# A change to a kernel

A Trainium2 kernel in Tile for eight cores. Each change is traced through the code before it is run; then its result is given, and at the end why.

## The inputs

From the reference program:

~~~python
D_MODEL = 1024
BATCH = 1
SEQ = 256
DEPTH = 2
CHUNK = 64
QBLK = 128
EPS = 1e-6
A_HEADS = 8
A_HEAD_DIM = 64
A_WIDTH = A_HEADS * A_HEAD_DIM
A_DECAY_LORA = 64
A_AAA_LORA = 64
A_GATE_LORA = 128
A_GN_EPS = 64e-5
A_DECAY_SCALE = 0.6065306597126334
A_SHIFT_COLS = 3 * A_WIDTH + A_DECAY_LORA + A_AAA_LORA + A_GATE_LORA
A_SPLIT_POINTS = (A_WIDTH, 2 * A_WIDTH, 3 * A_WIDTH, 3 * A_WIDTH + A_DECAY_LORA,
                  3 * A_WIDTH + A_DECAY_LORA + A_AAA_LORA)
B_HEADS = 8
B_HEAD_DIM = 64
B_WIDTH = B_HEADS * B_HEAD_DIM
C_HEADS = 4
C_QK_DIM = 64
C_V_DIM = 2 * C_QK_DIM
C_QK_COLS = C_HEADS * 2 * C_QK_DIM
C_WIDTH = C_HEADS * C_V_DIM
ROPE_THETA = 500000.0
C_ROT_DIMS = C_QK_DIM // 4
N_BRANCHES = 3
D_FF = 2816
CONV_WIDTH = 3
GROUP_POINTS = (A_SHIFT_COLS,
                A_SHIFT_COLS + 3 * B_WIDTH,
                A_SHIFT_COLS + 3 * B_WIDTH + 2 * C_QK_COLS + C_WIDTH)
IN_COLS = GROUP_POINTS[2] + N_BRANCHES * D_MODEL
def setup_float32(seed: int = 0) -> dict:
    key = jax.random.key(0)
    ks = iter(jax.random.split(key, 40))
    nrm = lambda shape, scale: scale * jax.random.normal(next(ks), shape, jnp.float32)
    L, D = DEPTH, D_MODEL
    return {
        'x': nrm((BATCH, SEQ, D), 1.0),
        'norm_mix_g': 1.0 + nrm((L, D), 0.02),
        'norm_ffn_g': 1.0 + nrm((L, D), 0.02),
        'w_in': nrm((L, D, IN_COLS), D ** -0.5),
        'rwkv_mu': jax.random.uniform(next(ks), (L, A_SHIFT_COLS), jnp.float32),
        'rwkv_w0': nrm((L, A_WIDTH), 0.5),
        'rwkv_w_up': nrm((L, A_DECAY_LORA, A_WIDTH), 0.5 * A_DECAY_LORA ** -0.5),
        'rwkv_a0': nrm((L, A_WIDTH), 0.5),
        'rwkv_a_up': nrm((L, A_AAA_LORA, A_WIDTH), 0.5 * A_AAA_LORA ** -0.5),
        'rwkv_g_up': nrm((L, A_GATE_LORA, A_WIDTH), A_GATE_LORA ** -0.5),
        'rwkv_k_k': 0.85 + nrm((L, A_WIDTH), 0.05),
        'rwkv_k_a': 1.0 + nrm((L, A_WIDTH), 0.05),
        'rwkv_r_k': nrm((L, A_HEADS, A_HEAD_DIM), 0.1),
        'rwkv_ln_w': 1.0 + nrm((L, A_WIDTH), 0.02),
        'rwkv_ln_b': nrm((L, A_WIDTH), 0.02),
        'diff_lambda': nrm((L, 4, C_QK_DIM), 0.1),
        'diff_subln_g': 1.0 + nrm((L, C_V_DIM), 0.02),
        'w_branch_a': nrm((L, A_WIDTH, D), A_WIDTH ** -0.5),
        'w_branch_b': nrm((L, B_WIDTH, D), B_WIDTH ** -0.5),
        'w_branch_c': nrm((L, C_WIDTH, D), C_WIDTH ** -0.5),
        'w_out': nrm((L, D, D), D ** -0.5),
        'ffn_w_up': nrm((L, D, 2 * D_FF), D ** -0.5),
        'ffn_conv_w': nrm((L, CONV_WIDTH, 2 * D_FF), CONV_WIDTH ** -0.5),
        'ffn_conv_b': nrm((L, 2 * D_FF), 0.02),
        'ffn_w_down': nrm((L, D_FF, D), D_FF ** -0.5),
        'norm_final_g': 1.0 + nrm((D,), 0.02),
    }
def setup_float32(seed=0):
    import zlib
    import numpy as np
    out = dict(_drawn_inputs(seed))
    spreads = {}
    factors = {'norm_ffn_g': 2.879,
     'rwkv_k_k': 8.0,
     'rwkv_ln_w': 7.148,
     'rwkv_ln_b': 6.401,
     'diff_lambda': 5.249,
     'diff_subln_g': 4.801,
     'ffn_conv_b': 2.954,
     'norm_final_g': 2.794}
    for name, (base, spread) in spreads.items():
        noise = np.random.default_rng([zlib.crc32(name.encode()), seed]).standard_normal(out[name].shape)
        drawn = base * np.exp(spread * noise) if base else spread * noise
        out[name] = __import__('jax').numpy.asarray(drawn.astype(out[name].dtype))
    for name, factor in factors.items():
        out[name] = (out[name] * factor).astype(out[name].dtype)
    return out
def setup_inputs():
    return {k: jnp.asarray(v).astype(jnp.bfloat16) for k, v in setup_float32(0).items()}
~~~

## The kernel

This version passes the check below. Parts that the changes do not touch are left out, as marked.

~~~python
import math
import numpy as np
import ml_dtypes
import concourse.bass as bass
from concourse import mybir
F32 = mybir.dt.float32
BF = mybir.dt.bfloat16
ACTF = mybir.ActivationFunctionType
ALU = mybir.AluOpType
AX = mybir.AxisListType
ALL = ("core_a", "core_b", "hbm")
L = 2
DBG = False
KAP = 0.6065306597126334 / 2.0
# ... lines 15 to 24 left out
def _consts():
    i = np.arange(128)
    eye = (i[:, None] == i[None, :]).astype(np.float32)
    ge = (i[:, None] >= i[None, :]).astype(np.float32)
# ... lines 29 to 31 left out
    mid = (i <= 63).astype(np.float32)[:, None]
    cum = np.concatenate([le - mid, lt - mid], axis=1)
    rope = np.zeros((128, 128), np.float32)
    for m in range(2):
        for d in range(8):
            rope[m * 64 + d + 8, m * 64 + d] = -1.0
            rope[m * 64 + d, m * 64 + d + 8] = 1.0
    inv = 500000.0 ** (-np.arange(0, 16, 2, dtype=np.float32) / 16.0)
    ang = np.arange(256, dtype=np.float32)[None, :] * inv[:, None].astype(np.float32)
    cs = np.ones((128, 256), np.float32)
    sn = np.zeros((128, 256), np.float32)
    for m in range(2):
# ... lines 44 to 50 stand in the diff
    c = 0
    for n, a in parts:
        off[n] = (c, a.shape[1])
        c += a.shape[1]
    tab = np.concatenate([a for _, a in parts], axis=1).astype(ml_dtypes.bfloat16)
    per = []
    for r in range(8):
        h = r % 2
        tq = h * 128 + i
        sk = np.arange(256)
        msk = np.where((sk[None, :] // 64) <= (tq[:, None] // 64), 0.0, NEG)
        per.append(np.concatenate([msk, cs[:, h * 128:h * 128 + 128], sn[:, h * 128:h * 128 + 128]], axis=1))
    per = np.stack(per).astype(ml_dtypes.bfloat16)
    return off, tab, per
def kernel(tc, ins, outs):
    nc = tc.nc
    from contextlib import ExitStack
    with ExitStack() as es:
        sb = es.enter_context(tc.sbuf_pool(name="sb", bufs=1))
        pp = es.enter_context(tc.psum_pool(name="pp", bufs=1))
        _body(tc, nc, ins, outs[0], sb, pp, es)
def _body(tc, nc, ins, out, sb, pp, es):
    V, S, G, T, SP = nc.vector, nc.scalar, nc.gpsimd, nc.tensor, nc.sync
    off, tab_np, per_np = _consts()
    tab_d = nc.inline_tensor(tab_np, name="ctab")
    per_d = nc.inline_tensor(per_np, name="cper")
# ... lines 77 to 83 stand in the diff
          "ra": 2, "rb": 2, "ro": 2}
    def sbt(shape, dt, name):
        cnt[0] += 1
        nb = int(np.prod(shape[1:])) * (4 if dt == F32 else 2)
        if name in ("xt", "xg0", "xsc", "of"):
            return sb.tile(shape, dt, name=f"{name}_{cnt[0]}", tag="big", bufs=3)
        if inlayer[0]:
            return sb.tile(shape, dt, name=f"{name}_{cnt[0]}", tag=name, bufs=NB.get(name, 1))
        return sb.tile(shape, dt, name=f"{name}_{cnt[0]}")
    BANKS = {"pj": 2, "pa": 2, "px": 2, "pb": 2}
    def ps(tag, shape=None, dt=F32):
        cnt[0] += 1
        shape = shape or [128, 256]
        full = [128, 512] if dt == F32 else [128, 1024]
        t = pp.tile(full, dt, name=f"{tag}_{cnt[0]}", tag=tag, bufs=BANKS[tag])
        n = int(np.prod(shape[1:]))
        v = t[0:shape[0], 0:n]
        if len(shape) == 3:
            v = v.rearrange("p (a b) -> p a b", a=shape[1])
        return v
    def mm(o, l, r, start, stop, **kw):
        T.matmul(o, lhsT=l, rhs=r, start=start, stop=stop, **kw)
    NT = tab_np.shape[1]
    eye = sbt([128, 128], BF, "eye")
# ... lines 108 to 110 left out
    per = sbt([128, 512], BF, "per")
    def C(n):
        o, w = off[n]
        return tab[:, o:o + w]
# ... lines 115 to 127 left out
        "gc": (1280, 128, 6912, 128),
    }
    class W:
        pass
    ws = []
# ... lines 133 to 139 stand in the diff
        w.up = sbt([128, 8, 704], BF, f"up{l}")
        w.dn = sbt([128, 3, 8, 128], BF, f"dn{l}")
        ws.append(w)
    FT = [(0, 128), (128, 128), (256, 96)]
    def load_win(l, names):
        src = ins["w_in"][l]
        for n in names:
            c, wd, base, mul = groups[n]
            if mul is None:
                sl = src[:, base:base + wd]
            elif mul == "c":
                sl = src[:, bass.ds(chead * 128 + base, wd)]
            else:
                sl = src[:, bass.ds(pid * mul + base, wd)]
            SP.dma_start(out=ws[l].win[:, :, c:c + wd], in_=sl.rearrange("(k p) c -> p k c", p=128))
# ... lines 155 to 163 stand in the diff
            SP.dma_start(out=ws[l].up[:, :, 352 * g:352 * g + 352],
                         in_=ins["ffn_w_up"][l][:, bass.ds(pid * 352 + 2816 * g, 352)].rearrange("(k p) c -> p k c", p=128))
    def load_dn(l):
        for t, (fo, fw) in enumerate(FT):
            SP.dma_start(out=ws[l].dn[0:fw, t, :, :],
                         in_=ins["ffn_w_down"][l].rearrange("(r q) c -> q r c", r=8)[fo:fo + fw])
# ... lines 170 to 179 stand in the diff
    SP.dma_start(out=eye[:], in_=tab_d[:, 0:128])
    for tb in range(2):
        SP.dma_start(out=xt[:, tb, :], in_=ins["x"][0, tb * 128:(tb + 1) * 128, :])
    Q = S
    Q.dma_start(out=prow[0:8, :], in_=ins["norm_mix_g"][0].rearrange("(k p) -> k p", p=128))
    for l in range(L):
        Q.dma_start(out=prow[14 + 2 * l:16 + 2 * l, :], in_=ins["rwkv_mu"][l, 1536:1792].rearrange("(w c) -> w c", w=2))
    G.dma_start(out=p64[:, 0:192].rearrange("l (g c) -> l g c", g=3),
                in_=ins["rwkv_mu"][:, 0:1536].rearrange("l (g c) -> l g c", g=3)[:, :, bass.ds(gpid * 64, 64)])
    G.dma_start(out=prow[8:9, :], in_=ins["norm_mix_g"][1:2, bass.ds(gpid * 128, 128)])
    for i, n in enumerate(("rwkv_a0", "rwkv_k_k", "rwkv_k_a")):
# ... lines 191 to 199 stand in the diff
    G.dma_start(out=gup[:], in_=ins["rwkv_g_up"][:, :, :].rearrange("l p c -> p l c"))
    G.dma_start(out=lnw[:].rearrange("p l c -> p (l c)"), in_=ins["rwkv_ln_w"][:, :].rearrange("l c -> (l c)").partition_broadcast(128))
    G.dma_start(out=lnb[:].rearrange("p l c -> p (l c)"), in_=ins["rwkv_ln_b"][:, :].rearrange("l c -> (l c)").partition_broadcast(128))
    G.dma_start(out=dlam[:].rearrange("p l a c -> p (l a c)"), in_=ins["diff_lambda"][:, :, :].rearrange("l a c -> (l a c)").partition_broadcast(128))
    G.dma_start(out=crow[0:6, :].rearrange("r (g c) -> r g c", g=2),
                in_=ins["ffn_conv_w"][:, :, :].rearrange("l j (g c) -> (l j) g c", g=2)[:, :, bass.ds(gpid * 352, 352)])
    G.dma_start(out=crow[6:8, :].rearrange("r (g c) -> r g c", g=2),
                in_=ins["ffn_conv_b"][:, :].rearrange("l (g c) -> l g c", g=2)[:, :, bass.ds(gpid * 352, 352)])
    SP.dma_start(out=tab[:], in_=tab_d[:, :])
    SP.dma_start(out=xsl[:], in_=ins["x"][0, :, bass.ds(pid * 128, 128)].rearrange("(b p) d -> p b d", p=128))
    load_win(0, ("qb", "kb", "vb", "cq", "ck", "cv"))
    SP.dma_start(out=per[:], in_=per_d[bass.ds(pid, 1), :, :].rearrange("o p c -> (o p) c"))
# ... lines 212 to 216 left out
    G.memset(mhalf[:], -0.5)
    onesf = sbt([128, 128], F32, "onesf")
    V.memset(onesf[:], 1.0)
    zb = sbt([128, 1], F32, "zb")
    mixbuf = [sbt([128, 257], BF, f"mixbuf{i}") for i in range(4)]
    for b in mixbuf:
        V.memset(b[:, 0:1], 0.0)
# ... lines 224 to 234 stand in the diff
        dests.append(exs[n][:])
    exs["F0"], exs["F1"] = exs["BC"], exs["M"]
    cc = es.enter_context(tc.collective(replica_groups=[list(range(8))], shared_outs=dests, sems=10 * L))
    semi = [0]
    def bcast(n, src, l):
# ... lines 240 to 242 left out
        inc = cc.remote_dma_broadcast_einops(dst, src, remote_sem=s, repeat="R p f -> S p R f")
        cc.wait_inc(s, inc, acquire=[dst])
        if DBG:
            d = nc.dram_tensor(f"dbg_ex{n}{l}", list(dst.shape), F32 if n[0] == "S" else BF)
# ... lines 247 to 251 left out
    ppr = ps("pa", [128, 8], BF)
# ... lines 253 to 258 left out
        S.activation(out=junk[:], in_=xt[:, tb, :], func=ACTF.Square, accum_out=ss0[:, tb:tb + 1])
    for k in range(8):
        p = ps(("px", "pb")[k % 2], [128, 256], BF)
# ... lines 262 to 269 left out
        V.tensor_scalar(out=ve[:], in0=ss, scalar1=1.0 / 1024.0, scalar2=1e-6, op0=ALU.mult, op1=ALU.add)
        vr = sbt([128, 2], F32, "vr0")
        G.tensor_tensor(out=vr[:], in0=ve[:], in1=mhalf[:], op=ALU.pow)
        return vr
    def bc_rs(vr, name):
# ... lines 275 to 277 left out
        p = ps("pb")
        mm(p, onesf[:], dgr[:].rearrange("p a b -> p (a b)"), True, True)
        rs = sbt([128, 256], F32, name)
# ... lines 281 to 284 left out
    rs = bc_rs(vr, "rs")
    inlayer[0] = False
    p64c = sbt([128, 12], F32, "p64c")
    pp2 = ps("pa", [128, 12], BF)
# ... lines 289 to 294 left out
    ppr2 = ps("pa", [128, 18], BF)
    tr_small(ppr2, prow[:, :], 18)
    V.tensor_copy(pcol[:, 8:18], ppr2[:, 8:18])
    vmu, a0, k_k, k_a, r_k = [(lambda i: (lambda l: p64c[0:64, i + l:i + l + 1]))(i) for i in (2, 4, 6, 8, 10)]
    der = sbt([64, 5, L], F32, "der")
    V.tensor_scalar(out=der[:, 0, :], in0=p64c[0:64, 6:8], scalar1=-1.0, scalar2=None, op0=ALU.mult)
    V.tensor_scalar(out=der[:, 1, :], in0=p64c[0:64, 6:8], scalar1=0.5, scalar2=None, op0=ALU.mult)
    V.tensor_scalar(out=der[:, 2, :], in0=p64c[0:64, 4:6], scalar1=0.5, scalar2=None, op0=ALU.mult)
    V.tensor_scalar(out=der[:, 3, :], in0=p64c[0:64, 8:10], scalar1=0.5, scalar2=None, op0=ALU.mult)
    V.tensor_scalar(out=der[:, 4, :], in0=p64c[0:64, 8:10], scalar1=-0.5, scalar2=1.0, op0=ALU.mult, op1=ALU.add)
    mus = sbt([128, L, 4, 2], F32, "mus")
    for l in range(L):
        V.tensor_copy(mus[:, l, 0, 0:1], pcol[:, 14 + 2 * l:15 + 2 * l])
        V.tensor_copy(mus[:, l, 3, 0:1], pcol[:, 15 + 2 * l:16 + 2 * l])
        V.tensor_copy(mus[:, l, 1, 0:1], p64c[:, l:l + 1])
        V.tensor_copy(mus[0:64, l, 2, 0:1], p64c[0:64, 2 + l:3 + l])
    for l in range(L):
        for i in (0, 1, 3):
# ... lines 313 to 326 stand in the diff
        xs = sbt([128, 256], F32, "xs")
        p = ps("pb", [128, 256], BF)
        for tb in range(2):
            T.transpose(p[:, tb * 128:(tb + 1) * 128], xsl[:, tb, :], eye[:])
        S.copy(xs[:], p)
        guh = sbt([128, L, 64], BF, "guh")
        G.tensor_scalar(out=guh[:], in0=gup[:], scalar1=0.5, scalar2=None, op0=ALU.mult)
        gfh = sbt([128, L], F32, "gfh")
        G.tensor_scalar(out=gfh[:], in0=pcol[:, 9:11], scalar1=0.5, scalar2=None, op0=ALU.mult)
        cw = sbt([128, 6, 8], F32, "cw")
        pc = ps("pb", [128, 6, 8], BF)
# ... lines 338 to 344 left out
        for l in range(L):
            linit = 0.8 - 0.6 * float(np.exp(-0.3 * l))
            pr = sbt([128, 2, 64], F32, "pr")
            G.tensor_tensor(out=pr[:], in0=dlam[:, l, 0:4:2, :], in1=dlam[:, l, 1:4:2, :], op=ALU.mult)
            sm = sbt([128, 2], F32, "sm")
            V.tensor_reduce(out=sm[:], in_=pr[:], axis=AX.X, op=ALU.add)
            ex = sbt([128, 2], F32, "ex")
            S.activation(out=ex[:], in_=sm[:], func=ACTF.Exp)
            lm = sbt([128, 1], F32, f"nlam{l}")
            V.tensor_tensor(out=lm[:], in0=ex[:, 1:2], in1=ex[:, 0:1], op=ALU.subtract)
            V.tensor_scalar(out=lm[:], in0=lm[:], scalar1=-linit, scalar2=None, op0=ALU.add)
            nlam.append(lm)
            sg = sbt([128, 1], F32, f"sg{l}")
# ... lines 358 to 363 stand in the diff
    for l in range(L):
        w = ws[l]
        def proj(c, wd, pt, rhs):
            for k in range(8):
                mm(pt, w.win[:, k, c:c + wd], rhs[:, k, :], k == 0, k == 7)
        if l > 0:
            pass
        def mixin(idx, c, n):
            pt = ps("pj", [n, 256])
# ... lines 373 to 410 stand in the diff
        fd0 = sbt([64, 1], F32, "fd0")
# ... lines 412 to 449 stand in the diff
            par = PAR[:, c, :, :].rearrange("p a t -> p (a t)")
            p1 = ps("pa")
# ... lines 452 to 514 stand in the diff
        V.tensor_copy(U1[:], X[1][:, 0:64])
        po = [ps("px", [128, 64]), ps("pa", [128, 64])]
        mm(po[0], LMK[0][:, 128:256], vt[:, 0, :], True, False)
        mm(po[0], LMB[0][:, 128:256], U0[:], False, True)
# ... lines 519 to 533 stand in the diff
        for c in range(2):
            mm(pg[:, c, 0:64], sgt[:, c * 128:(c + 1) * 128], guh[:, l, :], True, False)
            mm(pg[:, c, 0:64], C("ones"), guh[:, l, :], False, True)
            mm(pg[:, c, 64:65], rkk[:, c * 128:(c + 1) * 128], C("ones")[0:64, 0:1], True, True)
        gb_ = sbt([128, 2, 66], F32, "gb")
        S.copy(gb_[:, :, 0:65], pg[:, :, 0:65])
        w1 = sbt([128, 2, 64], F32, "w1")
        b1_ = sbt([128, 2, 64], F32, "b1")
        G.tensor_tensor(out=w1[:], in0=gb_[:, :, 0:64], in1=lnw[:, l, :].unsqueeze(1).to_broadcast([128, 2, 64]), op=ALU.mult)
        for c in range(2):
            V.scalar_tensor_tensor(out=b1_[:, c, :], in0=vt[:, c, :], scalar=gb_[:, c, 64:65], in1=lnb[:, l, :], op0=ALU.mult, op1=ALU.add)
        b2_ = sbt([128, 2, 64], F32, "b2")
        G.tensor_tensor(out=b2_[:], in0=b1_[:], in1=gb_[:, :, 0:64], op=ALU.mult)
# ... lines 547 to 552 left out
        V.tensor_scalar(out=ve[:], in0=mv[:, :, 1], scalar1=64e-5, scalar2=None, op0=ALU.add)
        vrg = sbt([128, 2], F32, "vr")
        G.tensor_tensor(out=vrg[:], in0=ve[:], in1=mhalf[:, 0:2], op=ALU.pow)
        y = sbt([128, 2, 64], BF, "y")
        t1 = sbt([128, 2, 64], F32, "t1")
        for c in range(2):
# ... lines 559 to 593 stand in the diff
            for k in range(8):
                mm(pvv, xsc[:, k, c * 128:(c + 1) * 128], w.win[:, k, 832:1024], k == 0, k == 7)
            S.copy(vbc[:, c, :], pvv)
        es_, sums = [], sbt([128, 2], F32, "sums")
        nm = sbt([128, 2], F32, "nm")
# ... lines 599 to 605 stand in the diff
            S.activation(out=e_[:], in_=pc_, func=ACTF.Exp, scale=0.125, bias=nm[:, m:m + 1], accum_out=sums[:, m:m + 1])
            es_.append(e_)
        rc = sbt([128, 1], F32, "rc")
# ... lines 609 to 614 stand in the diff
        for c in range(2):
            T.transpose(pat[:, c, :], At[:, c * 128:(c + 1) * 128], eye[:])
        ATs = sbt([128, 2, 128], BF, "ATs")
        S.copy(ATs[:], pat)
        poc = ps("pb", [128, 128])
# ... lines 620 to 623 left out
        S.activation(out=osq[:], in_=poc, func=ACTF.Square, scale=128.0 ** -0.5, accum_out=ms[:])
        s2 = sbt([128, 1], F32, "s2")
        V.scalar_tensor_tensor(out=s2[:], in0=sums[:, 0:1], scalar=1e-6, in1=sums[:, 0:1], op0=ALU.mult, op1=ALU.mult)
        V.tensor_tensor(out=s2[:], in0=s2[:], in1=ms[:], op=ALU.add)
        vsr = sbt([128, 1], F32, "vsr")
        G.tensor_tensor(out=vsr[:], in0=s2[:], in1=mhalf[:, 0:1], op=ALU.pow)
        oy = sbt([128, 128], BF, "oy")
        S.activation(out=oy[:], in_=poc, func=ACTF.Copy, scale=vsr[:])
        pyc = ps("pb", [128, 128], BF)
# ... lines 633 to 655 stand in the diff
        mm(pob[64:128, :], vbc[:, 1, 0:64], AB[:, 1, :], False, True)
        V.tensor_copy(payb[:, 128:256], pob)
        exBC = bcast("BC", payb[:], l)
        exA = bcast("A", payA[:], l)
        gts = []
        for gi in range(3):
            pgt = ps("pj")
            proj(1024 + gi * 128, 128, pgt, xsc)
            gt_ = sbt([128, 256], BF, "gt")
            S.activation(out=gt_[:], in_=pgt, func=ACTF.Tanh, scale=0.5)
            gts.append(gt_)
# ... lines 667 to 673 left out
        G.tensor_scalar(out=xsg[:], in0=xs[:], scalar1=pcol[:, 9 + l:10 + l], scalar2=None, op0=ALU.mult)
        pmC = ps("px")
        for h in range(4):
            mm(pmC.rearrange("p (a t) -> p a t", a=2), w.wc[:, h, :], exBC[:, 2 * h:2 * h + 2, 0:128], h == 0, h == 3)
        mC = sbt([128, 256], F32, "mC")
        V.scalar_tensor_tensor(out=mC[:], in0=gts[2][:], scalar=1.0, in1=pmC, op0=ALU.add, op1=ALU.mult)
        mB = sbt([128, 256], F32, "mB")
        for i in range(2):
            pmB = ps("pb", [128, 128])
            for h in range(8):
# ... lines 684 to 703 stand in the diff
            sqs = sbt([128, 256], BF, "sqs")
            S.activation(out=sqs[:], in_=xsv, func=ACTF.Square)
            pst = ps("pb", [128, 2])
            for tb in range(2):
                mm(pst[:, tb:tb + 1], sqs[:, tb * 128:(tb + 1) * 128], C("ones")[:, 0:1], True, True)
# ... lines 709 to 712 left out
            V.tensor_reduce(out=ss[:], in_=st_[:].rearrange("p r t -> p t r"), axis=AX.X, op=ALU.add)
            return make_rs(ss[:])
        vr1 = stats(xs1[:], "S1")
        rs1 = bc_rs(vr1, "rs")
        gn = pcol[:, 8:9] if l + 1 < L else pcol[:, 11:12]
# ... lines 718 to 737 stand in the diff
                V.tensor_tensor(out=ub[0:fw, 2:258], in0=pu[0:fw, :], in1=rs1[0:fw, :], op=ALU.mult)
            pcv = []
            for gi in range(2):
                ub = ubuf[gi * 3 + t]
                pc2 = ps("pa")
# ... lines 743 to 746 left out
            S.activation(out=sl_[0:fw, :], in_=pcv[0][0:fw, :], func=ACTF.Silu, bias=cw[0:fw, t, 6 + l:7 + l])
            act = sbt([128, 256], BF, f"act{t}")
            V.scalar_tensor_tensor(out=act[0:fw, :], in0=pcv[1][0:fw, :], scalar=cw[0:fw, 3 + t, 6 + l:7 + l], in1=sl_[0:fw, :],
                                   op0=ALU.add, op1=ALU.mult)
# ... lines 751 to 759 stand in the diff
        if l + 1 < L:
# ... lines 761 to 775 stand in the diff
            load_dn(l + 1)
    of = sbt([128, 2, 1024], BF, "of")
    for tb in range(2):
        p = ps("pa", [128, 8, 128], BF)
        for k in range(8):
            T.transpose(p[:, k, :], x2[:, k, tb * 128:(tb + 1) * 128], eye[:])
        V.tensor_scalar(out=of[:, tb, 0:512], in0=p.rearrange("p a b -> p (a b)")[:, 0:512], scalar1=vr[:, tb:tb + 1], scalar2=None, op0=ALU.mult)
        S.activation(out=of[:, tb, 512:1024], in_=p.rearrange("p a b -> p (a b)")[:, 512:1024], func=ACTF.Copy, scale=vr[:, tb:tb + 1])
        SP.dma_start(out=out[0, tb * 128:(tb + 1) * 128, :], in_=of[:, tb, :])
~~~

## The check

Each version is built for the chip and then run in the instruction-level simulator with its race detector on. The run must end, and the outputs must be finite and agree with the reference within bounds. A version can fail by a data race, a semaphore race, a deadlock, NaN or inf, wrong values, a read of memory that it has not written, or a refusal by the build. The simulator fills memory that was never written with NaN and refuses most reads of bytes that still belong to an earlier tile. Tile gives a tile its slot at its first write; tiles of one tag take their slots in the order in which the code first writes them, while other ready work may be reordered; a deadlock over slots is found when the kernel is built.

## Change 1, to the kernel above

~~~diff
--- before.py
+++ after.py
@@ -44,7 +44,7 @@
         for b in range(2):
             cs[m * 64 + b * 8:m * 64 + b * 8 + 8] = np.cos(ang)
             sn[m * 64 + b * 8:m * 64 + b * 8 + 8] = np.sin(ang)
-    parts = [("eye", eye), ("ones", np.ones((128, 128), np.float32)), ("ntri", -ge), ("nones", -np.ones((128, 128), np.float32)),
+    parts = [("eye", eye), ("ones", np.ones((128, 128), np.float32)), ("ntri", -8.0 * ge), ("nones", -8.0 * np.ones((128, 128), np.float32)),
              ("cum", cum), ("negb", np.concatenate([NEG * (1.0 - lt), NEG * (1.0 - lt), np.zeros((128, 128), np.float32)], axis=1)), ("rope", rope), ("cos", cs), ("sin", sn),
              ("mar", np.concatenate([lt, le], axis=1)), ("ml", gt)]
     off = {}
@@ -77,7 +77,7 @@
     pid = SP.partition_id()
     gpid = G.partition_id()
     chead = pid // 2
-    vhalf = V.partition_id() % 2
+    thalf = T.partition_id() % 2
     cnt = [0]
     inlayer = [False]
     NB = {"nq": 4, "xb": 4, "lc": 2, "LMB": 2, "LMK": 2, "gt": 3, "e": 2, "sl": 2, "xs": 2, "xsg": 2, "stp": 2, "dgr": 1,
@@ -133,7 +133,7 @@
     for l in range(L):
         w = W()
         w.win = sbt([128, 8, 1408], BF, f"win{l}")
-        w.wa = sbt([64, 8, 128], BF, f"wa{l}")
+        w.wa = sbt([128, 8, 128], BF, f"wa{l}")
         w.wb = sbt([128, 8, 128], BF, f"wb{l}")
         w.wc = sbt([128, 4, 128], BF, f"wc{l}")
         w.wo = sbt([128, 8, 128], BF, f"wo{l}")
@@ -155,9 +155,9 @@
     def load_br(l):
         w = ws[l]
         SP.dma_start(out=w.wc[:], in_=ins["w_branch_c"][l].rearrange("(h p) c -> p h c", p=128))
-        for i in range(2):
-            SP.dma_start(out=w.wb[64 * i:64 * i + 64, :, :], in_=ins["w_branch_b"][l].rearrange("(h p) c -> p h c", p=64))
-        SP.dma_start(out=w.wa[:], in_=ins["w_branch_a"][l].rearrange("(h p) c -> p h c", p=64))
+        for n, t in (("w_branch_b", w.wb), ("w_branch_a", w.wa)):
+            for i in range(2):
+                SP.dma_start(out=t[64 * i:64 * i + 64, :, :], in_=ins[n][l].rearrange("(h p) c -> p h c", p=64))
         SP.dma_start(out=w.wo[:], in_=ins["w_out"][l].rearrange("(h p) c -> p h c", p=128))
     def load_up(l):
         for g in range(2):
@@ -170,10 +170,10 @@
     prow = sbt([18, 128], BF, "prow")
     p64 = sbt([2, 448], BF, "p64")
     crow = sbt([8, 704], BF, "crow")
-    wup = sbt([64, L, 64], BF, "wup")
+    wup = sbt([128, L, 64], BF, "wup")
+    V.memset(wup[:], 0.0)
     aup = sbt([128, L, 64], BF, "aup")
     gup = sbt([128, L, 64], BF, "gup")
-    w0r = sbt([1, L, 64], BF, "w0r")
     lnw = sbt([128, L, 64], BF, "lnw")
     lnb = sbt([128, L, 64], BF, "lnb")
     dlam = sbt([128, L, 4, 64], BF, "dlam")
@@ -191,9 +191,9 @@
         Q.dma_start(out=p64[:, 192 + 64 * i:256 + 64 * i], in_=ins[n][:, :])
     Q.dma_start(out=p64[:, 384:448], in_=ins["rwkv_r_k"][:, 0, :])
     load_win(0, ("dd", "k", "r", "v"))
-    Q.dma_start(out=wup[:], in_=ins["rwkv_w_up"][:, :, :].rearrange("l p c -> p l c"))
+    Q.dma_start(out=wup[0:64, :, :], in_=ins["rwkv_w_up"][:, :, :].rearrange("l p c -> p l c"))
     Q.dma_start(out=aup[64:128, :, :], in_=ins["rwkv_a_up"][:, :, :].rearrange("l p c -> p l c"))
-    Q.dma_start(out=w0r[:], in_=ins["rwkv_w0"][:, :].rearrange("(o l) c -> o l c", o=1))
+    Q.dma_start(out=wup[64:65, :, :], in_=ins["rwkv_w0"][:, :].rearrange("(o l) c -> o l c", o=1))
     Q.dma_start(out=prow[9:11, :], in_=ins["norm_ffn_g"][:, :])
     Q.dma_start(out=prow[11:12, :], in_=ins["norm_final_g"][:].rearrange("(o c) -> o c", o=1))
     Q.dma_start(out=prow[12:14, :], in_=ins["diff_subln_g"][:, :])
@@ -224,11 +224,19 @@
     ubuf = [sbt([128, 258], BF, f"ubuf{i}") for i in range(6)]
     for b in ubuf:
         G.memset(b[:, 0:2], 0.0)
+    padded = {}
+    for n, shp in (("PAR", [128, 2, 2, 128]), ("PB", [128, 256]), ("PK", [128, 256]), ("kq", [128, 256]), ("tdw", [128, 256]),
+                   ("ZT", [128, 128]), ("kBp", [128, 256]), ("qr2", [128, 2, 128]), ("th", [128, 2, 128]), ("aum", [128, L, 2, 128])):
+        padded[n] = sbt(shp, BF, n)
+        (V if n in ("tdw", "th", "aum", "PB", "PAR") else G).memset(padded[n][:], 0.0)
+    V.memset(padded["tdw"][64:65, :], 1.0)
+    fst = sbt([128, 1], F32, "fst")
+    V.memset(fst[:], 0.0)
     vtz = sbt([128, 2, 128], BF, "vtz")
     V.memset(vtz[:], 0.0)
     exs = {}
     dests = []
-    for n, shp, dt in (("BC", [128, 8, 256], BF), ("A", [64, 8, 256], BF), ("M", [128, 8, 256], BF), ("X1", [128, 8, 256], BF),
+    for n, shp, dt in (("BC", [128, 8, 256], BF), ("A", [128, 8, 128], BF), ("M", [128, 8, 256], BF), ("X1", [128, 8, 256], BF),
                        ("S1", [128, 8, 2], F32), ("F2", [96, 8, 256], BF),
                        ("X2", [128, 8, 256], BF), ("S2", [128, 8, 2], F32)):
         exs[n] = sbt(shp, dt, f"ex{n}")
@@ -313,14 +321,16 @@
             V.tensor_scalar(out=mus[:, l, i, 1:2], in0=mus[:, l, i, 0:1], scalar1=-1.0, scalar2=1.0, op0=ALU.mult, op1=ALU.add)
         V.tensor_scalar(out=mus[0:64, l, 2, 1:2], in0=mus[0:64, l, 2, 0:1], scalar1=-1.0, scalar2=1.0, op0=ALU.mult, op1=ALU.add)
     md = [sbt([128, 4, 2, 128], BF, f"md{l}") for l in range(L)]
-    aum = sbt([128, L, 2, 64], BF, "aum")
+    aum = padded["aum"]
+    for l in range(L):
+        (V if l == 0 else G).memset(md[l][64:128, 2, :, :], 0.0)
     def build_md(l, E):
         for i in range(4):
-            n = 64 if i in (0, 2) else 128
+            n = 64 if i == 2 else 128
             for j in range(2):
                 E.tensor_scalar(out=md[l][0:n, i, j, 0:n], in0=eye[0:n, 0:n], scalar1=mus[0:n, l, i, j:j + 1], scalar2=None, op0=ALU.mult)
                 if i == 0:
-                    E.tensor_scalar(out=aum[64:128, l, j, :], in0=aup[64:128, l, :], scalar1=mus[64:128, l, 0, j:j + 1], scalar2=None,
+                    E.tensor_scalar(out=aum[64:128, l, j, 0:64], in0=aup[64:128, l, :], scalar1=mus[64:128, l, 0, j:j + 1], scalar2=None,
                                     op0=ALU.mult)
     build_md(0, V)
     def late_setup():
@@ -358,6 +368,13 @@
             V.tensor_scalar(out=sg[:], in0=pcol[:, 12 + l:13 + l], scalar1=1.0 - linit, scalar2=None, op0=ALU.mult)
             subgs.append(sg)
         return xs, guh, gfh, cw, nlam, subgs
+    def warm(n, src):
+        p = ps("pj")
+        for _ in range(n):
+            mm(p, eye[:], src, True, True)
+    dact = sbt([128, 2], F32, "dact")
+    def preload(func, src):
+        S.activation(out=dact[0:64, 0:1], in_=src[0:64], func=func)
     inlayer[0] = True
     xall = xg0
     late = None
@@ -373,38 +390,36 @@
             proj(c, n, pt, xall)
             V.tensor_tensor(out=mixbuf[idx][0:n, 1:257], in0=pt, in1=rs[0:n, :], op=ALU.mult)
             return mixbuf[idx]
-        def mixmm(o, idx, n, b):
-            mm(o, md[l][0:n, idx, 0, 0:n], b[0:n, 0:256], True, False)
-            mm(o, md[l][0:n, idx, 1, 0:n], b[0:n, 1:257], False, True)
+        def mixmm(o, idx, b):
+            mm(o, md[l][:, idx, 0, :], b[:, 0:256], True, False)
+            mm(o, md[l][:, idx, 1, :], b[:, 1:257], False, True)
+        PAR, PB, PK, kq, tdw, ZT, th = [padded[n] for n in ("PAR", "PB", "PK", "kq", "tdw", "ZT", "th")]
         b0 = mixin(0, 128, 128)
-        pdw = ps("pa", [64, 256])
-        mixmm(pdw, 0, 64, b0)
-        paa = ps("pa", [64, 256])
+        pdw = ps("pa")
+        mixmm(pdw, 0, b0)
+        paa = ps("pa")
         for j in range(2):
-            mm(paa, aum[64:128, l, j, :], b0[64:128, j:j + 256], j == 0, j == 1)
-        tdw = sbt([64, 256], BF, "tdw")
-        S.activation(out=tdw[:], in_=pdw, func=ACTF.Tanh)
+            mm(paa, aum[:, l, j, :], b0[:, j:j + 256], j == 0, j == 1)
+        S.activation(out=tdw[0:64, :], in_=pdw[0:64, :], func=ACTF.Tanh)
         pz = ps("pa", [128, 2, 64])
-        mm(pz, C("ones")[0:1, :], w0r[0:1, l, :].unsqueeze(1).to_broadcast([1, 2, 64]), True, True)
-        for c in range(2):
-            mm(pz[:, c, :], tdw[:, c * 128:(c + 1) * 128], wup[:, l, :], False, True, skip_group_check=True)
-        th = sbt([128, 2, 64], BF, "th")
-        S.activation(out=th[:], in_=pz, func=ACTF.Tanh, scale=0.5)
-        pcum = ps("px", [64, 2, 256])
-        mm(pcum, C("ones")[:, 0:64], C("cum").unsqueeze(1).to_broadcast([128, 2, 256]), True, True)
-        for c in range(2):
-            mm(pcum[:, c, :], th[:, c, :], C("cum"), False, True, skip_group_check=True)
+        for c in range(2):
+            mm(pz[:, c, :], tdw[:, c * 128:(c + 1) * 128], wup[:, l, :], True, True)
+        S.activation(out=th[:, :, 0:64], in_=pz, func=ACTF.Tanh, scale=0.5)
+        pcum_ = ps("px", [128, 2, 256])
+        mm(pcum_, C("ones"), C("cum").unsqueeze(1).to_broadcast([128, 2, 256]), True, True)
+        for c in range(2):
+            mm(pcum_[:, c, :], th[:, c, :], C("cum"), False, True, skip_group_check=True)
+        pcum = pcum_[0:64]
         b1 = mixin(1, 0, 128)
-        pk = ps("px", [128, 256])
-        mixmm(pk, 1, 128, b1)
+        pk = ps("px")
+        mixmm(pk, 1, b1)
         tha = sbt([64, 256], BF, "tha")
-        S.activation(out=tha[:], in_=paa, func=ACTF.Tanh, scale=0.5, bias=der[:, 2, l:l + 1])
+        S.activation(out=tha[:], in_=paa[0:64, :], func=ACTF.Tanh, scale=0.5, bias=der[:, 2, l:l + 1])
         E1 = sbt([64, 256], BF, "E1")
         E1i = sbt([64, 256], BF, "E1i")
         E2 = sbt([64, 256], BF, "E2")
         v2 = lambda t: t.rearrange("p (c t) -> p c t", c=2)
-        kq = sbt([64, 256], BF, "kq")
-        S.activation(out=kq[:], in_=pk[0:64, :], func=ACTF.Square, scale=k_k(l))
+        S.activation(out=kq[0:64, :], in_=pk[0:64, :], func=ACTF.Square, scale=k_k(l))
         S.activation(out=v2(E1i[:]), in_=pcum[:, :, 0:128], func=ACTF.Exp, scale=KAP)
         S.activation(out=v2(E2[:]), in_=pcum[:, :, 128:256], func=ACTF.Exp, scale=-KAP)
         S.activation(out=v2(E1[:]), in_=pcum[:, :, 0:128], func=ACTF.Exp, scale=-KAP)
@@ -412,38 +427,22 @@
         S.copy(fd0[:], pcum[:, 0, 127:128])
         pn = ps("pa", [128, 2])
         for c in range(2):
-            mm(pn[:, c:c + 1], kq[:, c * 128:(c + 1) * 128], C("ones")[0:64, 0:1], True, True)
+            mm(pn[:, c:c + 1], kq[:, c * 128:(c + 1) * 128], C("ones")[:, 0:1], True, True)
         n2r = sbt([128, 2], F32, "n2r")
         V.tensor_scalar(out=n2r[:], in0=pn, scalar1=1e-24, scalar2=None, op0=ALU.max)
         V.reciprocal(n2r[:], n2r[:])
-        PAR = sbt([64, 2, 2, 128], BF, "PAR")
-        PB = sbt([64, 256], BF, "PB")
-        PK = sbt([64, 256], BF, "PK")
         a1 = sbt([64, 256], BF, "a1")
         V.tensor_scalar(out=a1[:], in0=tha[:], scalar1=der[:, 1, l:l + 1], scalar2=der[:, 1, l:l + 1], op0=ALU.mult, op1=ALU.add)
         ab = sbt([64, 256], BF, "ab")
         V.tensor_tensor(out=ab[:], in0=pk[0:64, :], in1=a1[:], op=ALU.mult)
-        V.tensor_tensor(out=PB[:], in0=ab[:], in1=E1i[:], op=ALU.mult)
-        V.scalar_tensor_tensor(out=PAR[:, :, 0, :], in0=v2(pk[0:64, :]), scalar=der[:, 0, l:l + 1], in1=v2(E2[:]), op0=ALU.mult, op1=ALU.mult)
-        V.tensor_tensor(out=PAR[:, :, 1, :], in0=v2(pk[64:128, :]), in1=v2(E1[:]), op=ALU.mult)
         km = sbt([64, 256], BF, "km")
         V.tensor_scalar(out=km[:], in0=tha[:], scalar1=der[:, 3, l:l + 1], scalar2=der[:, 4, l:l + 1], op0=ALU.mult, op1=ALU.add)
         kp = sbt([64, 256], BF, "kp")
         V.tensor_tensor(out=kp[:], in0=pk[0:64, :], in1=km[:], op=ALU.mult)
-        V.tensor_tensor(out=PK[:], in0=kp[:], in1=E1i[:], op=ALU.mult)
-        b2 = mixin(2, 384, 64)
-        pv = ps("pb", [128, 2, 64])
-        for c in range(2):
-            for j in range(2):
-                mm(pv[:, c, :], b2[0:64, c * 128 + j:c * 128 + j + 128], md[l][0:64, 2, j, 0:64], j == 0, j == 1)
-        vt = vtz[:, :, 0:64]
-        S.copy(vt, pv)
-        fd = sbt([64, 1], F32, "fd")
-        V.tensor_tensor(out=fd[:], in0=pcum[:, 1, 128:129], in1=fd0[:], op=ALU.subtract)
-        fst = sbt([64, 1], F32, "fst")
-        S.activation(out=fst[:], in_=fd[:], func=ACTF.Exp, scale=KAP)
-        rkk = sbt([64, 256], BF, "rkk")
-        V.scalar_tensor_tensor(out=rkk[:], in0=pk[64:128, :], scalar=r_k(l), in1=kp[:], op0=ALU.mult, op1=ALU.mult)
+        V.tensor_tensor(out=PB[0:64, :], in0=ab[:], in1=E1i[:], op=ALU.mult)
+        V.scalar_tensor_tensor(out=PAR[0:64, :, 0, :], in0=v2(pk[0:64, :]), scalar=der[:, 0, l:l + 1], in1=v2(E2[:]), op0=ALU.mult, op1=ALU.mult)
+        V.tensor_tensor(out=PAR[0:64, :, 1, :], in0=v2(pk[64:128, :]), in1=v2(E1[:]), op=ALU.mult)
+        V.tensor_tensor(out=PK[0:64, :], in0=kp[:], in1=E1i[:], op=ALU.mult)
         P, Pt, LMK, LMB, X = [None] * 2, [None] * 2, [None] * 2, [None] * 2, [None] * 2
         for c in range(2):
             cs = slice(c * 128, (c + 1) * 128)
@@ -452,63 +451,83 @@
             mm(p1, PB[:, cs], par, True, True)
             LMB[c] = sbt([128, 256], BF, "LMB")
             V.scalar_tensor_tensor(out=LMB[c][:], in0=p1, scalar=n2r[:, c:c + 1], in1=C("mar"), op0=ALU.mult, op1=ALU.mult)
-        for c in range(2):
-            plc = ps("pa", [128, 128], BF)
-            T.transpose(plc, LMB[c][:, 0:128], eye[:])
+        plc = ps("pb", [128, 2, 128], BF)
+        for c in range(2):
+            T.transpose(plc[:, c, :], LMB[c][:, 0:128], eye[:])
             lc = sbt([128, 128], BF, "lc")
-            (V.tensor_copy if c == 0 else S.copy)(lc[:], plc)
+            (V.tensor_copy if c == 0 else S.copy)(lc[:], plc[:, c, :])
             P[c] = lc[:]
             Pt[c] = LMB[c][:, 0:128]
+        def square(i, c):
+            pq = ps("pa", [128, 2, 128])
+            mm(pq[:, 1, :], P[c], Pt[c], True, True)
+            if i < 5:
+                mm(pq[:, 0, :], Pt[c], P[c], True, True)
+            return pq
+        pqs = [square(0, c) for c in range(2)]
+        b2 = mixin(2, 384, 128)
+        pv = ps("pb", [128, 2, 64])
+        for c in range(2):
+            for j in range(2):
+                mm(pv[:, c, :], b2[:, c * 128 + j:c * 128 + j + 128], md[l][:, 2, j, 0:64], j == 0, j == 1)
+        vt = vtz[:, :, 0:64]
+        S.copy(vt, pv)
+        p2 = ps("pb", [128, 2, 256])
         for c in range(2):
             cs = slice(c * 128, (c + 1) * 128)
             par = PAR[:, c, :, :].rearrange("p a t -> p (a t)")
-            p2 = ps("pa")
-            mm(p2, PK[:, cs], par, True, True)
+            mm(p2[:, c, :], PK[:, cs], par, True, True)
             LMK[c] = sbt([128, 256], BF, "LMK")
-            V.tensor_tensor(out=LMK[c][:], in0=p2, in1=C("mar"), op=ALU.mult)
+            V.tensor_tensor(out=LMK[c][:], in0=p2[:, c, :], in1=C("mar"), op=ALU.mult)
+        rkk = sbt([64, 256], BF, "rkk")
+        V.scalar_tensor_tensor(out=rkk[:], in0=pk[64:128, :], scalar=r_k(l), in1=kp[:], op0=ALU.mult, op1=ALU.mult)
+        fd = sbt([64, 1], F32, "fd")
+        V.tensor_tensor(out=fd[:], in0=pcum[:, 1, 128:129], in1=fd0[:], op=ALU.subtract)
+        S.activation(out=fst[0:64, :], in_=fd[:], func=ACTF.Exp, scale=KAP)
         n_ = [64, 128]
         for c in range(2):
             X[c] = ps("px", [128, n_[c]])
             mm(X[c], LMK[c][:, 0:128], vtz[:, c, 0:n_[c]], True, True)
             if c == 1:
-                mm(X[c][:, 64:128], PAR[:, 1, 0, :], eye[0:64, 0:64], False, True, skip_group_check=True)
-        pbt = ps("pb", [128, 2, 64], BF)
-        T.transpose(pbt[:, 0, :], PB[:, 0:128], eye[0:64, 0:64])
-        T.transpose(pbt[:, 1, :], PK[:, 0:128], eye[0:64, 0:64])
-        bt = sbt([128, 2, 64], BF, "bt")
+                mm(X[c][:, 64:128], PAR[:, 1, 0, :], eye[:, 0:64], False, True, skip_group_check=True)
+        pbt = ps("pb", [128, 2, 128], BF)
+        T.transpose(pbt[:, 0, :], PB[:, 0:128], eye[:])
+        T.transpose(pbt[:, 1, :], PK[:, 0:128], eye[:])
+        bt = sbt([128, 2, 128], BF, "bt")
         S.activation(out=bt[:, 0, :], in_=pbt[:, 0, :], func=ACTF.Copy, scale=n2r[:, 0:1])
         S.copy(bt[:, 1, :], pbt[:, 1, :])
-        ZT = None
         for i in range(7):
+            nP, nPt = [None] * 2, [None] * 2
             for c in range(2):
                 if i < 6:
-                    pq = ps("pa", [128, 2, 128])
-                    mm(pq[:, 1, :], P[c], Pt[c], True, True)
-                    if i < 5:
-                        mm(pq[:, 0, :], Pt[c], P[c], True, True)
-                xb = sbt([128, n_[c]], BF, "xb")
-                (V.tensor_copy if c == 0 else S.copy)(xb[:], X[c])
-                mm(X[c], Pt[c], xb[:], False, True, skip_group_check=True)
-                if i == 6 and c == 1:
-                    pzt = ps("pa", [64, 128])
-                    mm(pzt, xb[:, 64:128], eye[:], True, False)
-                    mm(pzt, xb[:, 64:128], Pt[c], False, True)
-                    ZT = sbt([64, 128], BF, "ZT")
-                    S.copy(ZT[:], pzt)
-                if i < 6:
+                    pq = pqs[c]
                     nq = sbt([128, 2, 128], BF, "nq")
                     ev = V.tensor_copy if c == 0 else S.copy
                     if i < 5:
                         ev(nq[:], pq)
                     else:
                         ev(nq[:, 1, :], pq[:, 1, :])
-                    P[c], Pt[c] = nq[:, 0, :], nq[:, 1, :]
+                    nP[c], nPt[c] = nq[:, 0, :], nq[:, 1, :]
+            oP, oPt = P, Pt
+            if i < 6:
+                P, Pt = nP, nPt
+                if i < 5:
+                    pqs = [square(i + 1, c) for c in range(2)]
+            for c in range(2):
+                xb = sbt([128, n_[c]], BF, "xb")
+                (V.tensor_copy if c == 0 else S.copy)(xb[:], X[c])
+                mm(X[c], oPt[c], xb[:], False, True, skip_group_check=True)
+                if i == 6 and c == 1:
+                    pzt = ps("pa", [128, 128])
+                    mm(pzt, xb[:], eye[:], True, False)
+                    mm(pzt, xb[:], oPt[c], False, True)
+                    S.copy(ZT[0:64, :], pzt[64:128, :])
         U0 = sbt([128, 64], BF, "U0")
         V.tensor_copy(U0[:], X[0])
-        pS = ps("pa", [64, 64])
+        pS = ps("pa", [128, 64])
         mm(pS, bt[:, 1, :], vt[:, 0, :], True, False)
         mm(pS, bt[:, 0, :], U0[:], False, True)
-        S0 = sbt([64, 64], BF, "S0")
+        S0 = sbt([128, 64], BF, "S0")
         V.tensor_scalar(out=S0[:], in0=pS, scalar1=fst[:], scalar2=None, op0=ALU.mult)
         mm(X[1][:, 0:64], ZT[:], S0[:], False, True, skip_group_check=True)
         U1 = sbt([128, 64], BF, "U1")
@@ -519,15 +538,21 @@
         mm(po[1], LMK[1][:, 128:256], vt[:, 1, :], True, False)
         mm(po[1], PAR[:, 1, 1, :], S0[:], False, False)
         mm(po[1], LMB[1][:, 128:256], U1[:], False, True)
-        V.tensor_scalar(out=zb[:], in0=U1[:, 0:1], scalar1=0.0, scalar2=None, op0=ALU.mult)
         if late is None:
             inlayer[0] = False
             late = late_setup()
             xs, guh, gfh, cw, nlam, subgs = late
             inlayer[0] = True
-        b3 = mixin(3, 256, 128)
+        xsc = sbt([128, 8, 256], BF, "xsc")
+        for k in range(8):
+            E = V if k in (1, 3, 5) else G
+            E.tensor_tensor(out=xsc[:, k, :], in0=xall[:, k, :], in1=rs[:], op=ALU.mult)
+        b3 = mixbuf[3]
+        pt3 = ps("pj")
+        proj(256, 128, pt3, xsc)
+        S.copy(b3[:, 1:257], pt3)
         pdg = ps("pb")
-        mixmm(pdg, 3, 128, b3)
+        mixmm(pdg, 3, b3)
         sgt = sbt([128, 256], BF, "sgt")
         S.activation(out=sgt[:], in_=pdg, func=ACTF.Tanh, scale=0.5)
         pg = ps("pb", [128, 2, 66])
@@ -559,35 +584,35 @@
             V.scalar_tensor_tensor(out=t1[:, c, :], in0=po[c], scalar=mv[:, c, 0:1], in1=w1[:, c, :], op0=ALU.subtract, op1=ALU.mult)
         for c in range(2):
             V.scalar_tensor_tensor(out=y[:, c, :], in0=t1[:, c, :], scalar=vrg[:, c:c + 1], in1=b2_[:, c, :], op0=ALU.mult, op1=ALU.add)
-        py = ps("pa", [64, 256], BF)
-        for c in range(2):
-            T.transpose(py[:, c * 128:(c + 1) * 128], y[:, c, :], eye[:])
-        payA = sbt([64, 256], BF, "payA")
+        py = ps("pa", [128, 128], BF)
+        T.transpose(py, y[:].rearrange("p c v -> p (c v)"), eye[:])
+        payA = sbt([128, 128], BF, "payA")
         V.tensor_copy(payA[:], py)
-        xsc = sbt([128, 8, 256], BF, "xsc")
-        for k in range(8):
-            E = V if k in (1, 3, 5) else G
-            E.tensor_tensor(out=xsc[:, k, :], in0=xall[:, k, :], in1=rs[:], op=ALU.mult)
         pck = ps("pj")
         proj(704, 128, pck, xsc)
         ck = sbt([128, 256], BF, "ck")
         S.copy(ck[:], pck)
-        pcq = ps("pj")
-        proj(576, 128, pcq, xsc)
+        pcq = ps("pj", [128, 128])
+        for k in range(8):
+            mm(pcq, w.win[:, k, 576:704], xsc[:, k, bass.ds(thalf * 128, 128)], k == 0, k == 7)
         cqs = sbt([128, 128], BF, "cqs")
-        V.tensor_copy(cqs[:], pcq[:, bass.ds(vhalf * 128, 128)])
-        def rope(src, cosap, sinap, n):
+        S.copy(cqs[:], pcq)
+        def rope(src, cosap, sinap, n, split=None):
             pr_ = ps("pb", [128, n])
             mm(pr_, C("rope"), src, True, True)
             a_ = sbt([128, n], BF, "ra")
             G.tensor_tensor(out=a_[:], in0=src, in1=cosap, op=ALU.mult)
             b_ = sbt([128, n], BF, "rb")
             V.tensor_tensor(out=b_[:], in0=pr_, in1=sinap, op=ALU.mult)
+            if split is not None:
+                for m in range(2):
+                    V.tensor_tensor(out=split[m * 64:(m + 1) * 64, m, :], in0=a_[m * 64:(m + 1) * 64, :], in1=b_[m * 64:(m + 1) * 64, :], op=ALU.add)
+                return split
             o_ = sbt([128, n], BF, "ro")
             V.tensor_tensor(out=o_[:], in0=a_[:], in1=b_[:], op=ALU.add)
             return o_
         kr_ = rope(ck[:], C("cos"), C("sin"), 256)
-        qr_ = rope(cqs[:], per[:, 256:384], per[:, 384:512], 128)
+        qr_ = rope(cqs[:], per[:, 256:384], per[:, 384:512], 128, padded["qr2"])
         vbc = sbt([128, 2, 192], BF, "vbc")
         for c in range(2):
             pvv = ps("pj", [128, 192])
@@ -599,7 +624,7 @@
         for m in range(2):
             pc_ = ps("pb")
             mm(pc_, eye[:], per[:, 0:256], True, False)
-            mm(pc_, qr_[m * 64:(m + 1) * 64, :], kr_[m * 64:(m + 1) * 64, :], False, True)
+            mm(pc_, qr_[:, m, :], kr_[:], False, True)
             V.tensor_reduce(out=nm[:, m:m + 1], in_=pc_, axis=AX.X, op=ALU.max)
             V.tensor_scalar(out=nm[:, m:m + 1], in0=nm[:, m:m + 1], scalar1=-0.125, scalar2=None, op0=ALU.mult)
             e_ = sbt([128, 256], BF, "e")
@@ -609,6 +634,7 @@
         V.reciprocal(rc[:], sums[:, 1:2])
         qn = sbt([128, 1], F32, "qn")
         V.scalar_tensor_tensor(out=qn[:], in0=sums[:, 0:1], scalar=nlam[l][:], in1=rc[:], op0=ALU.mult, op1=ALU.mult)
+        V.tensor_scalar(out=zb[:], in0=sums[:, 1:2], scalar1=0.0, scalar2=None, op0=ALU.mult)
         At = sbt([128, 256], BF, "At")
         V.scalar_tensor_tensor(out=At[:], in0=es_[1][:], scalar=qn[:], in1=es_[0][:], op0=ALU.mult, op1=ALU.add)
         pat = ps("pb", [128, 2, 128], BF)
@@ -633,23 +659,22 @@
         T.transpose(pyc, oy[:], eye[:])
         payb = sbt([128, 256], BF, "payb")
         V.tensor_scalar(out=payb[:, 0:128], in0=pyc, scalar1=subgs[l][:], scalar2=None, op0=ALU.mult)
+        qB = mixbuf[2]
+        kBp = padded["kBp"]
         pqk = ps("pj")
         proj(448, 128, pqk, xsc)
-        qB = sbt([64, 256], BF, "qB")
-        kB = sbt([64, 256], BF, "kB")
-        S.activation(out=qB[:], in_=pqk[0:64, :], func=ACTF.Copy, scale=0.125)
-        S.copy(kB[:], pqk[64:128, :])
-        pz_ = ps("pb", [128, 3, 128])
+        S.copy(kBp[64:128, :], pqk[64:128, :])
+        pz_ = ps("pj", [128, 3, 128])
         mm(pz_, eye[:], C("negb"), True, True)
         for c in range(2):
-            mm(pz_[:, c, :], kB[:, c * 128:(c + 1) * 128], qB[:, c * 128:(c + 1) * 128], False, True, skip_group_check=True)
-        mm(pz_[:, 2, :], kB[:, 0:128], qB[:, 128:256], False, True, skip_group_check=True)
+            mm(pz_[:, c, :], kBp[:, c * 128:(c + 1) * 128], qB[:, 1 + c * 128:1 + (c + 1) * 128], False, True, skip_group_check=True)
+        mm(pz_[:, 2, :], kBp[:, 0:128], qB[:, 129:257], False, True, skip_group_check=True)
         spb = sbt([128, 3, 128], BF, "spb")
-        S.activation(out=spb[:], in_=pz_, func=ACTF.Softplus, bias=zb[:])
+        S.activation(out=spb[:], in_=pz_, func=ACTF.Softplus, scale=0.125, bias=zb[:])
         mm(pz_[:, 2, :], C("nones"), spb[:, 1, :], False, False, skip_group_check=True)
         mm(pz_, C("ntri"), spb[:].rearrange("p a b -> p (a b)"), False, True, skip_group_check=True)
         AB = sbt([128, 3, 128], BF, "ABt")
-        S.activation(out=AB[:], in_=pz_, func=ACTF.Exp)
+        S.activation(out=AB[:], in_=pz_, func=ACTF.Exp, scale=0.125)
         pob = ps("pb", [128, 128])
         mm(pob[0:64, :], vbc[:, 0, 0:64], AB[:, 0, :], True, True)
         mm(pob[64:128, :], vbc[:, 0, 0:64], AB[:, 2, :], True, False)
@@ -684,20 +709,24 @@
                 mm(pmB, w.wb[64 * i:64 * i + 64, h, :], exBC[64 * i:64 * i + 64, h, 128:256], h == 0, h == 7)
             V.scalar_tensor_tensor(out=mB[:, i * 128:i * 128 + 128], in0=gts[1][:, i * 128:i * 128 + 128], scalar=1.0, in1=pmB, op0=ALU.add, op1=ALU.mult)
         V.tensor_tensor(out=mB[:], in0=mB[:], in1=mC[:], op=ALU.add)
-        pmA = ps("pa")
-        for h in range(8):
-            mm(pmA, w.wa[:, h, :], exA[:, h, :], h == 0, h == 7)
         mA = sbt([128, 256], F32, "mA")
-        V.scalar_tensor_tensor(out=mA[:], in0=gts[0][:], scalar=1.0, in1=pmA, op0=ALU.add, op1=ALU.mult)
+        for i in range(2):
+            pmA = ps("pa", [128, 128])
+            for h in range(8):
+                mm(pmA, w.wa[64 * i:64 * i + 64, h, :], exA[64 * i:64 * i + 64, h, :], h == 0, h == 7)
+            V.scalar_tensor_tensor(out=mA[:, i * 128:i * 128 + 128], in0=gts[0][:, i * 128:i * 128 + 128], scalar=1.0, in1=pmA, op0=ALU.add, op1=ALU.mult)
         paym = sbt([128, 256], BF, "paym")
         V.tensor_tensor(out=paym[:], in0=mA[:], in1=mB[:], op=ALU.add)
         exM = bcast("M", paym[:], l)
+        warm(13, paym[:])
+        preload(ACTF.Silu, paym[:, 0:1])
         pw = ps("pa")
         for k in range(8):
             mm(pw, w.wo[:, k, :], exM[:, k, :], k == 0, k == 7)
         payx = sbt([128, 256], BF, "payx")
         V.scalar_tensor_tensor(out=payx[:], in0=pw, scalar=gfh[:, l:l + 1], in1=xsg[:], op0=ALU.mult, op1=ALU.add)
         x1 = bcast("X1", payx[:], l)
+        warm(13, payx[:])
         xs1 = sbt([128, 256], F32, "xs1")
         V.scalar_tensor_tensor(out=xs1[:], in0=pw, scalar=0.5, in1=xs[:], op0=ALU.mult, op1=ALU.add)
         def stats(xsv, n):
@@ -718,20 +747,14 @@
         xs1g = sbt([128, 256], F32, "xsg")
         G.tensor_scalar(out=xs1g[:], in0=xs1[:], scalar1=gn, scalar2=None, op0=ALU.mult)
         if l + 1 < L:
-            w1l = ws[l + 1].win
-            V.tensor_copy(w1l[0:1, 0, 0:1], x1[0:1, 0, 0:1])
-            V.tensor_copy(w1l[0:1, 0, 64:65], x1[0:1, 0, 0:1])
-            V.tensor_copy(w1l[0:1, 0, 128:129], x1[0:1, 0, 0:1])
-            V.tensor_copy(w1l[0:1, 0, 384:385], x1[0:1, 0, 0:1])
-            V.tensor_copy(w1l[0:1, 0, 448:449], x1[0:1, 0, 0:1])
-            V.tensor_copy(w1l[0:1, 0, 512:513], x1[0:1, 0, 0:1])
+            S.copy(ws[l + 1].win[0:1, 0, 0:576:64], x1[0:1, 0, 0:9])
             load_win(l + 1, ("dd", "k", "r", "v", "qb", "kb"))
             build_md(l + 1, G)
         pd = ps("px")
         for t in range(3):
             fo, fw = FT[t]
             for gi in range(2):
-                pu = ps("pj")
+                pu = ps("pb" if t == 1 else "pj")
                 for k in range(8):
                     mm(pu[0:fw, :], w.up[:, k, gi * 352 + fo:gi * 352 + fo + fw], x1[:, k, :], k == 0, k == 7)
                 ub = ubuf[gi * 3 + t]
@@ -751,9 +774,12 @@
             exF = bcast(f"F{t}", act[0:fw, :], l)
             for r in range(8):
                 mm(pd, w.dn[0:fw, t, r, :], exF[:, r, :], t == 0 and r == 0, t == 2 and r == 7)
+        if l + 1 < L:
+            preload(ACTF.Exp, act[:, 0:1])
         payx2 = sbt([128, 256], BF, "payx")
         V.scalar_tensor_tensor(out=payx2[:], in0=pd, scalar=gn, in1=xs1g[:], op0=ALU.mult, op1=ALU.add)
         x2 = bcast("X2", payx2[:], l)
+        warm(13, payx2[:])
         xs = sbt([128, 256], F32, "xs")
         V.tensor_tensor(out=xs[:], in0=pd, in1=xs1[:], op=ALU.add)
         vr = stats(xs[:], "S2")
@@ -761,15 +787,11 @@
             rs = bc_rs(vr, "rs")
             xall = x2
             wn = ws[l + 1]
-            for c in (576, 704, 832, 896, 1024, 1152, 1280):
-                V.tensor_copy(wn.win[0:1, 0, c:c + 1], x2[0:1, 0, 0:1])
-            for tt in (wn.wc, wn.wa, wn.wo, wn.up):
-                V.tensor_copy(tt[0:1, 0, 0:1], x2[0:1, 0, 0:1])
-            V.tensor_copy(wn.up[0:1, 0, 352:353], x2[0:1, 0, 0:1])
-            for i in range(2):
-                V.tensor_copy(wn.wb[64 * i:64 * i + 1, 0, 0:1], x2[64 * i:64 * i + 1, 0, 0:1])
-            for t in range(3):
-                V.tensor_copy(wn.dn[0:1, t, 0, 0:1], x2[0:1, 0, 0:1])
+            S.copy(wn.win[0:1, 0, 576:1408:64], x2[0:1, 0, 0:13])
+            for tt in (wn.wc, wn.wa, wn.wb, wn.wo):
+                S.copy(tt[:, 0, 0:1], x2[:, 0, 0:1])
+            S.copy(wn.up[0:1, 0, 0:704:352], x2[0:1, 0, 0:2])
+            S.copy(wn.dn[0:1, 0:3, 0, 0], x2[0:1, 0, 0:3])
             load_win(l + 1, ("vb", "cq", "ck", "cv", "ga", "gb", "gc"))
             load_br(l + 1)
             load_up(l + 1)
~~~

### Trace

1. Hunks in order.
- Tables: "ntri" and "nones" gain a factor 8.
- `vhalf` on V becomes `thalf` on T.
- `wa` becomes 128 partitions, loaded twice; `wup` takes w0 in row 64.
- New `padded` tiles and `fst`; `exA` becomes [128,8,128].
- `md`/`aum` are padded; `warm`, `preload` and `dact` are new.
- The decay and k projections contract over 128 rows, and `mixin(2, 384, 128)` is widened.
- `plc`, `p2` and `pv` share tag pb; squarings run one step ahead in pa.
- `xsc` and the `zb` write move; b3 is made from `xsc`.
- `payA` is [128,128]; `pcq` is sliced at the matmul; `qr2` is split.
- Branch B takes q from `mixbuf[2]`, `pz_` moves to pj, and scale 0.125 moves to the activations.
- `pmA` is done in halves; `pu` for t=1 is in pb; touch writes move to S.

2. Decay bias. `V.memset(wup[:], 0.0)` precedes the DMAs into `wup[0:64]` and `wup[64:65]`. `tdw` is zeroed, row 64 set to 1, and each layer rewrites only `tdw[0:64, :]`. Token sum: rows 0–63 give tanh·w_up, row 64 gives 1·w0, rows 65–127 give 0·0. The old `w0r` term is reproduced, in layer 1 too, because no line overwrites row 64.

3. `md`, `aum`. For i=0, n=128, so `md[:, 0, j, :]` is fully written; `mus[:, l, 0, 0:1]` comes from 128 rows of `pcol`. For i=2, rows 64–127 come from the new memset and rows 0–63, columns 0–63 from `build_md`. Is `md[0:64,2,j,64:128]` ever read? The only reader is `md[l][:, 2, j, 0:64]`, so no. `aum` is zero outside [64:128, ..., 0:64]; `paa[0:64]` equals the old product.

4. `th`, `pcum`. `th[:, :, 0:64]` is written and the rest is zero. `pcum_` is 2×256 fp32, exactly one bank. The starting matmul covers it all and the per-c matmuls accumulate; `pcum_[0:64]` holds the old values.

5. Zero-padded products. PAR, PB, PK and kq are written in rows 0–63 only, with rows 64–127 memset. `bt` is [128,2,128], written whole from two 128-wide transposes, with zero columns 64–127. So `pS` rows 64–127 are 0. `fst` has zeros there, so `S0` is fully written and finite. `ZT[0:64, :]` takes `pzt[64:128, :]`: `xb` columns 64–127 are the Z part, so those rows are right. The rest of ZT is zero.

6. Squaring pipeline. Before the loop, square(0) occupies both pa slots.
- i=0: `nq` c0 and c1 read them; `P, Pt = nP, nPt`; square(1) reuses the slots after both reads; X uses `oPt` = LMB.
- i=3: square(3) is copied out, square(4) issued, X uses the i=3 power.
- i=4: square(5,·) writes only `pq[:, 1, :]`.
- i=5: only `nq[:, 1, :]` is copied, and no square follows. Is unwritten `nq[:, 0, :]` read? At i=6 only `oPt` is used.

Seven factors remain. `nq` has 4 slots; generation i+2 needs those of generation i, whose readers (the squares and X) are all coded earlier.

7. PSUM slots. Between square(0) and its evacuation the tags used are pj, pb and px, so no pa request waits on itself. In px: pcum_, pk, X[0], X[1]. All readers of pcum_ (`fd`, `fd0`, the Exps) and of pk (ending with `rkk`) now stand before X[0]. po[0] takes X[0]'s slot after U0. po[1] takes pa after `ZT` and `S0` have read pzt and pS, and py uses the other slot. pb: plc, pv, p2, pbt each have their reader before the slot is needed again. No cycle.

8. Shared banks. plc holds two transposes with V and S reading its halves, and p2 holds two groups. PE writing c=1 beside a V read of c=0 would be the collision the Trainium skill warns of on its PSUM page. They are one tile, and Tile orders same-bank accesses of two engines. Neither group accumulates across the other's start, so cleared bits harm nothing.

9. Branch B. `proj(384, 128)` yields v in rows 0–63 and, as the old `proj(448, ...)` shows, q in rows 64–127; multiplication by rs normalises q. `kBp[64:128]` is k, and rows 0–63 are zero, so v rows contribute nothing. Column offset: `qB[:, 1 + c*128:...]` matches the one-column shift, and 129:257 is chunk 1. Scaling: 0.125·(8-fold sums) restores the unit sums, and −8 is exact in bf16. The mask becomes NEG/8; the same NEG already survives scale 0.125 in branch C through `per`. NEG's value is left out. The accumulation order on `pz_` is kept. pj has two slots for pqk and pz_, and pqk's sole reader is `kBp`.

10. `zb`. Its write now follows `sums`, both columns of which come from accum_out. The printed reader is Softplus, after it. Any reader in left-out lines before that point cannot be seen.

11. `xsc` and `b3`. Tag "big" has 3 slots, shared by the tiles named xt, xg0, xsc and `of`. The second xsc takes xt's slot, finished in setup; `of` takes a freed one. b3 column 0 is still the zero memset, columns 1–256 come from normalised data, equal to the former multiply by rs.

12. `pcq`. The register-offset slice is on the moving operand, 128 columns at 0 or 128, in SBUF. Every `xsc[:, k, :]` is written earlier. V used such an offset before; that T accepts it is not shown by a line. `qr2` halves: [0:64,0] and [64:128,1] are written, the others zeroed; both V inputs start in the same quadrant.

13. A exchange. Transposing `(c v)` puts chunk c in rows 64c..64c+63, tokens along the free axis. `exA[64i:64i+64, h, :]` against `wa[64i:...]` gives columns of chunk i. The two pmA tiles have separate banks, which the row-tile warning demands. The `dst` line of `bcast` is left out.

14. Touch writes. 0:576:64 gives 9 elements against `x1[..., 0:9]`; 576:1408:64 gives 13 against 0:13; up gives 2, dn 3. Each byte is overwritten by a following load, including all of wa and wb. Layer 1 weights have no earlier reader.

15. `warm` and `preload`. The pj tile is written by starting matmuls and never read, and src is a written payload that the broadcast only reads. `act[:, 0:1]` at t=2 has 96 written rows; preload reads 64. `dact` is allocated outside the layer. pu in pb for t=1 follows the rs1 broadcast's read.

16. Space. exA shrinks by 2048 bytes, qB and w0r vanish; qr2, th and aum add about 1.3 KB. The net is not growth.

17. Nothing certain was found. The riskiest new access is the T-side `bass.ds(thalf * 128, 128)`, closed as to data by the `xsc` writes before it; next is `mixbuf[2]` as q, closed by the zero rows of `kBp`. The forecast is that the version passes, with a small chance of a build refusal or an unseen reader.

Verdict before the run: it passes the check (chance of passing: 84 in 100).

### Result

The version passed the check.

## Why change 1 passed

A near version read memory that it had not written, or went out of bounds:

~~~text
concourse.bass_interp.WorkerFailure: Worker process crashed during simulation: 2 (exit code 1), 3 (exit code 1), 5 (exit code 1), 7 (exit code 1), 8 (exit code 1)
Worker 2 raised RuntimeError: Attempt to read data for sbuf tensor act2_290_1138 (id: 204) accessed memory that's partially uninitialized
(The other workers' errors are in this exception's `raised`, and on stderr.)
~~~

From that version to this one:

~~~diff
--- before.py
+++ after.py
@@ -375,5 +375,5 @@
     dact = sbt([128, 2], F32, "dact")
     def preload(func, src):
-        S.activation(out=dact[:, 0:1], in_=src, func=func)
+        S.activation(out=dact[0:64, 0:1], in_=src[0:64], func=func)
     inlayer[0] = True
     xall = xg0
~~~

The place where it could most easily have broken is the added `preload(ACTF.Exp, act[:, 0:1])` under `if l + 1 < L:`. After the `t` loop, `act` is still the last trip's tile. `FT` ends in `(256, 96)`, so fw is 96, and the only printed write is `V.scalar_tensor_tensor(out=act[0:fw, :], ...)`. Rows 96 to 127 of that [128, 256] tile have no printed writer.

The line that keeps it right is `S.activation(out=dact[0:64, 0:1], in_=src[0:64], func=func)`: rows 0 to 63 lie inside the 96.

The near version read `src` whole, all 128 rows. Its message names `act2`, the t=2 tile, as "partially uninitialized", which fits the 32 missing rows; the read sites differ in this line only. The Silu call was safe either way, because `paym` is written on all 128 rows.

The rule comes from the check and the message: the simulator refuses most reads of bytes never written, this activation's among them, even where the result goes unused. No printed line reads `dact`, so on a chip stale rows would likely do no harm (not run).

The other new full-height operands also have writers, among them the zeroed `padded` tiles, `wup` with w0 in row 64, and the memset of `md[l][64:128, 2, :, :]`.

The trace in hindsight. Step 15 decided it: "`act[:, 0:1]` at t=2 has 96 written rows; preload reads 64". The recount agrees, and this is the access that broke the near version, though step 17 ranked the `thalf` slice as riskiest instead.



Steps 9 (the value of NEG), 10 (readers of `zb`) and 13 (the `dst` line of `bcast`) rested on left-out lines. Step 12 left open whether T accepts a register offset in its moving operand. The result settles these doubts for the build and the simulator only; nothing about a chip follows.

To carry over. When a dummy activation is added to load a table early, count the rows its source tile has had written, above all for a loop variable left over from a shorter last trip.
